# A change to a kernel

A Trainium2 kernel in raw Bass. Each change is traced through the code before it is run; then its result is given, and at the end why.

## The inputs

From the reference program:

~~~python
D_MODEL = 1024
BATCH = 1
SEQ = 2048
DEPTH = 1
EPS = 1e-6
GLA_HEADS = 4
GLA_DK = 48
GLA_DV = 96
GLA_QK_WIDTH = GLA_HEADS * GLA_DK
GLA_WIDTH = GLA_HEADS * GLA_DV
GLA_RANK = 16
GLA_GATE_NORM = 16.0
GLA_CHUNK = 64
FOX_HEADS = 6
FOX_DH = 64
FOX_WIDTH = FOX_HEADS * FOX_DH
FOX_BLOCK = 128
MEM_LEN = 256
MEM_HEADS = 4
MEM_DH = 64
MEM_WIDTH = MEM_HEADS * MEM_DH
MIX_WIDTH = GLA_WIDTH + FOX_WIDTH + MEM_WIDTH
IN_SPLITS = (GLA_QK_WIDTH, GLA_QK_WIDTH, GLA_WIDTH, GLA_RANK, GLA_WIDTH,
             FOX_WIDTH, FOX_WIDTH, FOX_WIDTH, FOX_HEADS, FOX_WIDTH,
             MEM_WIDTH, MEM_WIDTH)
IN_COLS = sum(IN_SPLITS)
kernel_name = "hymba_gla_fox_memory_block"
_drawn_inputs = setup_inputs
def setup_inputs(seed: int = 0) -> dict:
    key = jax.random.key(seed)
    ks = jax.random.split(key, 14)
    f32 = jnp.float32
    nrm = lambda k, s: jax.random.normal(k, s, f32)
    return {
        "x": nrm(ks[0], (BATCH, SEQ, D_MODEL)),
        "mem": nrm(ks[1], (BATCH, MEM_LEN, D_MODEL)),
        "norm_g": 1.0 + 0.02 * nrm(ks[2], (DEPTH, D_MODEL)),
        "w_in": nrm(ks[3], (DEPTH, D_MODEL, IN_COLS)) * D_MODEL ** -0.5,
        "w_alpha_up": nrm(ks[4], (DEPTH, GLA_RANK, GLA_QK_WIDTH)) * GLA_RANK ** -0.5,
        "b_alpha": 0.1 * nrm(ks[5], (DEPTH, GLA_QK_WIDTH)),
        "b_forget": 2.0 + 0.5 * nrm(ks[6], (DEPTH, FOX_HEADS)),
        "gla_norm_g": 1.0 + 0.02 * nrm(ks[7], (DEPTH, GLA_DV)),
        "mem_norm_g": 1.0 + 0.02 * nrm(ks[8], (DEPTH, D_MODEL)),
        "w_mem_kv": nrm(ks[9], (DEPTH, D_MODEL, 2 * MEM_WIDTH)) * D_MODEL ** -0.5,
        "w_out": nrm(ks[10], (DEPTH, MIX_WIDTH, D_MODEL)) * MIX_WIDTH ** -0.5,
        "final_norm_g": 1.0 + 0.02 * nrm(ks[11], (D_MODEL,)),
    }
def setup_inputs(seed=0):
    import zlib
    import numpy as np
    out = dict(_drawn_inputs(seed))
    spreads = {}
    factors = {'norm_g': 3.728,
     'b_alpha': 3.483,
     'gla_norm_g': 8.0,
     'mem_norm_g': 8.0,
     'final_norm_g': 2.829}
    for name, (base, spread) in spreads.items():
        noise = np.random.default_rng([zlib.crc32(name.encode()), seed]).standard_normal(out[name].shape)
        drawn = base * np.exp(spread * noise) if base else spread * noise
        out[name] = __import__('jax').numpy.asarray(drawn.astype(out[name].dtype))
    for name, factor in factors.items():
        out[name] = (out[name] * factor).astype(out[name].dtype)
    return out
~~~

## The kernel

This version passes the check below. Parts that the changes do not touch are left out, as marked.

~~~python
import concourse.bass as bass
from concourse import mybir
from contextlib import ExitStack
F32 = mybir.dt.float32
F32R = mybir.dt.float32r
BF16 = mybir.dt.bfloat16
ALU = mybir.AluOpType
ACT = mybir.ActivationFunctionType
AX = mybir.AxisListType
P = 128
D = 1024
T = 2048
M = 256
# ... lines 14 to 16 left out
CH = 512
NCH = T // CH
GLA_H, GLA_DK, GLA_DV, GLA_R, GLA_C, GLA_GATE = 4, 48, 96, 16, 64, 16.0
FOX_H, DH = 6, 64
# ... lines 21 to 24 left out
NSPLIT, NGATE, NRAW = 8, 8, 6
# ... lines 26 to 29 left out
HI, LO = 0, 1
# ... lines 31 to 35 left out
        self.split = dram("scr_split", [NSPLIT, 2, P, T], F32)
# ... lines 37 to 45 left out
class Pools:
# ... lines 47 to 54 left out
    def sb(self, name, shape, dt=F32, side="left"):
        return self.ctx.enter_context(self.nc.sbuf_tensor(f"{self.tag}_{name}", shape, dt, side=side))
    def ps(self, name, shape, dt=F32):
        return self.ctx.enter_context(self.nc.psum_tensor(f"{self.tag}_{name}", shape, dt))
    def sem(self, name):
        if self.cleared is None:
            return self.ctx.enter_context(self.nc.semaphore(f"{self.tag}_{name}"))
        sem = self.nc.alloc_semaphore(f"{self.tag}_{name}")
# ... lines 63 to 68 left out
        self.ident = k.sb("ident", [P, P])
# ... lines 70 to 90 left out
def memory_keys_values(nc, scr, consts, tokens, mem, mem_norm_g, w_mem_kv):
    ident = consts.ident
# ... lines 93 to 97 left out
    with ctx:
# ... lines 99 to 110 left out
        transposed, hi_done, lo_done, w_hi, w_lo, k_done, v_done, ev_hi, ev_lo, stored = map(
# ... lines 112 to 117 left out
        with nc.Block() as block:
            @block.sync
            def _(sp):
# ... lines 121 to 138 left out
            def _(act):
# ... lines 140 to 166 left out
            def _(dve):
# ... lines 168 to 199 left out
            def _(pool):
# ... lines 201 to 213 left out
            def _(pe):
# ... lines 215 to 243 left out
        self.nc, self.scr, self.ident, self.norm_g, self.w_tok = nc, scr, ident, norm_g, w_tok
# ... lines 245 to 321 left out
def project_tokens(nc, scr, tk, hT, fglr, w_cols):
# ... lines 323 to 325 left out
    with ctx:
# ... lines 327 to 329 left out
        (kept_hi, kept_lo, multiplied, v_hi, v_lo, v_stored0, v_stored1, pool_goes, act_goes) = map(
            k.sem, "kept_hi kept_lo multiplied v_hi v_lo v_stored0 v_stored1 pool_goes act_goes".split())
# ... lines 332 to 340 left out
        with nc.Block() as block:
            @block.sync
            def _(sp):
# ... lines 344 to 365 left out
            def _(act):
# ... lines 367 to 390 left out
            def _(dve):
# ... lines 392 to 404 left out
            def _(pool):
# ... lines 406 to 420 left out
            def _(pe):
# ... lines 422 to 461 left out
def columns_and_linear_attention(nc, scr, ident, gla_mask, opening, tk, hT, fglr, w_cols, b_forget, w_alpha_up, b_alpha,
# ... lines 463 to 469 left out
    GV = GLA_H * GLA_DV
    RING = 4
    PAIRS = 2
    QKW = GLA_H * GLA_DK
# ... lines 474 to 476 left out
    QT, MB = CH // P, M // P
# ... lines 478 to 480 left out
    with ctx:
# ... lines 482 to 493 left out
        with rows_ctx:
            kr = Pools(nc, rows_ctx, "rows")
            rT, a_full = kr.sb("rT", [FGLR, T]), kr.sb("a", [FOX_H, T])
            parts = [kr.sb(f"part{i}", [FOX_H, T], F32R) for i in (HI, LO)]
            rps = kr.ps("rps", [P, T])
# ... lines 499 to 505 left out
        with gla_ctx:
# ... lines 507 to 513 left out
            gate = [kg.sb(f"gate{s}", [P, 3, P]) for s in range(2)]
            kt, am = kg.sb("kt", [P, PAIRS * KR]), kg.sb("am", [P, GLA_H * P])
            S = [[kg.sb(f"S{r}{p}", [KR, W2]) for p in range(PAIRS)] for r in range(RING)]
            on, mx = kg.sb("on", [P, GV]), [kg.sb(f"mx{s}", [P, 3, P]) for s in range(2)]
            kps, aps, ops, ots = (kg.ps(n, [P, CH]) for n in ("kps", "aps", "ops", "ots"))
# ... lines 519 to 523 left out
        mgate, low, o = k.sb("mgate", [P, CH]), k.sb("low", [P, CH]), k.sb("o", [P, CH])
        pT = [[k.sb(f"pT{j}{i}", [P, CH], F32R) for i in (HI, LO)] for j in range(MB)]
        om = k.sb("om", [P, CH])
        mx2 = k.sb("mx2", [P, QT])
        nm, rsum, rinv = ([k.sb(f"{n}{s}", [P, QT]) for s in range(2)] for n in ("nm", "rsum", "rinv"))
# ... lines 529 to 553 left out
        cols_loaded, stored, m_stored = tk.cols_loaded, opening.stored, opening.memory_stored
        in_loaded, v_loaded, gate_loaded = (in_loaded0, in_loaded1), (v_loaded0, v_loaded1), (gate_loaded0, gate_loaded1)
# ... lines 556 to 559 left out
        with nc.Block() as block:
            @block.sync
            def _(sp):
                def load_inputs(n):
# ... lines 564 to 573 left out
                    for e in range(2):
                        rows = slice(HB * e, HB * e + GLA_DK)
                        for tile, r0 in ((q, 0), (kk_, QKW)):
                            src = scr.raw[r0:r0 + QKW, cols].rearrange("(p e r) t -> e r p t", p=PAIRS, e=2)[e]
                            sp.dma_start(tile[s][rows, :, :], src).then_inc(in_loaded[s], 16)
                def load_values(n):
                    if n >= 2:
                        sp.wait_ge(vT_done, n - 1)
                    src = scr.raw[2 * QKW:2 * QKW + GV, n * P:(n + 1) * P].rearrange("(j p) t -> p j t", p=P)
                    sp.dma_start(vc[n % 2][:, :, :], src).then_inc(v_loaded[n % 2], 16)
                def load_gate(n):
                    if n >= 2:
                        sp.wait_ge(mixed, n - 1)
                    if n % NCH == 0:
                        last = NCH * (NRAW + 2) + n // NCH
# ... lines 589 to 640 left out
                def open_first_head(n):
                    def send(dst, src):
                        sp.dma_start(dst.bitcast(F32), src).then_inc(opening.loaded, 16)
                    def split(tile, part):
                        return scr.split[tile, part, half(0), 0:CH]
# ... lines 646 to 729 left out
            def _(pe):
# ... lines 731 to 877 left out
            def _(act):
# ... lines 879 to 889 left out
                def exponentials(n):
# ... lines 891 to 894 left out
                    nc.scalar.activation(em[:, :, :], b[n % 2][:, :, :], ACT.Exp, scale=-gs).then_inc(em_done, 1)
                    act.wait_ge(tail_done, n + 1)
                    nc.scalar.activation(ee[:, :, :], tail[:, :, :], ACT.Exp, scale=gs).then_inc(ee_done, 1)
                    nc.scalar.activation(ep[:, :, :], b[n % 2][:, :, :], ACT.Exp, scale=gs).then_inc(ep_done, 1)
                def copy_values(n):
# ... lines 900 to 902 left out
                    nc.scalar.activation(vt[:, :], ots[:, 0:GV], ACT.Copy).then_inc(v_copied, 1)
                def copy_keys(n):
# ... lines 905 to 907 left out
                    nc.scalar.activation(kt[:, :], kps[:, 0:PAIRS * KR], ACT.Copy).then_inc(k_copied, 1)
# ... lines 909 to 917 left out
                def evacuate(u):
                    j, c = divmod(u, NCH)
                    s = u % 2
                    if CU.KINDS[j] == "split":
                        act.wait_ge(projected, u + 1)
                        act.wait_ge(stored[s], CU.sent_before(u))
                        nc.scalar.activation(stage[s][HI][:, :].bitcast(F32R), cps[s][:, :], ACT.Copy).then_inc(hi_done, 1)
                    elif CU.KINDS[j] == "gate":
                        act.wait_ge(projected, u + 1)
                        act.wait_ge(stored[s], CU.sent_before(u))
# ... lines 928 to 930 left out
                def memory_low(t):
# ... lines 932 to 935 left out
                    nc.scalar.activation(low[half(e), :], mops[t % 2][half(1 - e), :], ACT.Copy).then_inc(m_low, 1)
                def memory_high(t):
                    for j in range(MB):
# ... lines 939 to 941 left out
                        nc.scalar.activation(pT[j][HI][:, :], mtps[j][:, :], ACT.Copy).then_inc(m_pt_hi, 1)
# ... lines 943 to 956 left out
                nc.scalar.activation(rT[:, :], rps[0:FGLR, :], ACT.Copy).then_inc(rows_copied, 1)
# ... lines 958 to 960 left out
                nc.scalar.activation(a, a, ACT.Exp, scale=-1.0).then_inc(act_rows, 1)
# ... lines 962 to 987 left out
            def _(dve):
                def log_decays(g):
# ... lines 990 to 998 left out
                    nc.vector.tensor_tensor(la[:, :, :], la[:, :, :], zabs[:, :, :], ALU.subtract).then_inc(la_done, 1)
# ... lines 1000 to 1010 left out
                def decay_to_end(n):
# ... lines 1012 to 1015 left out
                    nc.vector.tensor_tensor(chunks(tail), bc[:, :, GLA_C - 1:GLA_C].to_broadcast([KR, 4, GLA_C]), bc,
                                            ALU.subtract).then_inc(tail_done, 1)
                def decayed_queries(n):
# ... lines 1019 to 1021 left out
                    nc.vector.scalar_tensor_tensor(qd[n % 2][:, :, :], q[n % 2][:, :, :], GLA_DK ** -0.5, ep[:, :, :],
                                                   ALU.mult, ALU.mult).then_inc(qd_done, 1)
# ... lines 1024 to 1031 left out
                def mask(n):
# ... lines 1033 to 1035 left out
                    nc.vector.tensor_tensor(am[:, :], aps[:, :], gla_mask[:, :, :].rearrange("p h t -> p (h t)"),
                                            ALU.mult).then_inc(masked, 1)
                def normalise(n):
                    dve.wait_ge(squared, GLA_H * (n + 1))
                    nc.vector.tensor_scalar(ms[:, :], ss[:, :], 1.0 / GLA_DV, EPS, ALU.mult, ALU.add).then_inc(ms_done, 1)
# ... lines 1041 to 1045 left out
                def advance_states(n):
# ... lines 1047 to 1050 left out
                    for e in range(2):
                        m = 2 * n + e
                        for p in range(PAIRS):
                            if m:
                                dve.wait_ge(state_done, 2 * PAIRS * (m - 1) + 2 * p + 2)
                            for h in range(2):
                                rows = slice(HB * h, HB * h + GLA_DK)
                                cols = slice(h * GLA_DV, (h + 1) * GLA_DV)
                                nc.vector.scalar_tensor_tensor(
# ... lines 1060 to 1062 left out
                                    ALU.mult, ALU.add).then_inc(state_done, 1)
                def gated(n):
# ... lines 1065 to 1068 left out
                    nc.vector.tensor_tensor(mx[n % 2][:, :, :], ots[:, 0:3 * P].rearrange("p (j t) -> p j t", t=P),
                                            gate[n % 2][:, :, :], ALU.mult).then_inc(mixed, 1)
                def evacuate(u):
                    j, c = divmod(u, NCH)
                    s = u % 2
                    if CU.KINDS[j] == "split":
# ... lines 1075 to 1077 left out
                        nc.vector.tensor_tensor(stage[s][LO][:, :].bitcast(F32R), cps[s][:, :], stage[s][HI][:, :],
                                                ALU.subtract).then_inc(evacuated, 1)
                    elif CU.KINDS[j] == "raw":
                        dve.wait_ge(projected, u + 1)
                        if u >= 2:
                            dve.wait_ge(stored[s], CU.sent_before(u))
# ... lines 1084 to 1091 left out
                def memory_low_part(t, j):
                    dve.wait_ge(m_pt_hi, MB * t + j + 1)
                    nc.vector.tensor_tensor(pT[j][LO][:, :], mtps[j][:, :], pT[j][HI][:, :].bitcast(F32), ALU.subtract
                                            ).then_inc(m_pt_lo, 1)
                def memory_maxima(t, n):
# ... lines 1097 to 1101 left out
                    nc.vector.tensor_scalar(nm[t % 2][:, tiles], mx2[:, tiles], -MSCALE, None, ALU.mult
                                            ).then_inc(m_maxed, 1)
                def memory_invert(t):
                    dve.wait_ge(m_expd, QT * (t + 1))
                    if t >= 2:
                        dve.wait_ge(m_normed, QT * (t - 1))
                    nc.vector.reciprocal(rinv[t % 2][:, :], rsum[t % 2][:, :]).then_inc(m_inverted, 1)
                def forget_sums():
                    dve.wait_ge(act_rows, 3)
                    nc.vector.scalar_tensor_tensor(f, f, 0.0, a, ALU.min, ALU.subtract).then_inc(dve_rows, 1)
# ... lines 1112 to 1114 left out
                    nc.vector.tensor_tensor_scan(f, f, a, 0.0, ALU.add, ALU.max).then_inc(dve_rows, 1)
                dve.wait_ge(rows_copied, 1)
                dve.wait_ge(bias_loaded, 16)
                nc.vector.tensor_scalar(f, f, bf[:, 0:1], None, ALU.add).then_inc(dve_rows, 1)
                for u in range(CU.UNITS):
# ... lines 1120 to 1124 left out
                    if n is not None:
# ... lines 1126 to 1132 left out
                        else:
                            if 0 <= n < NS:
                                advance_states(n)
                            if n >= 1:
                                gated(n - 1)
# ... lines 1138 to 1152 left out
            def _(pool):
                def split(j):
                    s = j % 2
                    pool.wait_ge(cols_loaded[s], 16 * (j // 2 + 1))
                    if j >= 2:
                        pool.wait_ge(projected, NCH * (j - 1))
                    nc.gpsimd.tensor_scalar(w[s][HI][:, :, :], w_raw[s][:, :, :], 1.0, 1.0, ALU.mult, ALU.mult
                                            ).then_inc(w_hi, 1)
                    pool.wait_ge(w_hi, j + 1)
                    nc.gpsimd.tensor_tensor(w[s][LO][:, :, :], w_raw[s][:, :, :], w[s][HI][:, :, :].bitcast(F32),
                                            ALU.subtract).then_inc(w_lo, 1)
                def forget_rows():
# ... lines 1165 to 1167 left out
                    nc.gpsimd.tensor_scalar(f, f, float(R), 1.0, ALU.mult, ALU.mult).then_inc(pool_rows, 1)
                    pool.wait_ge(pool_rows, 1)
                    nc.gpsimd.tensor_copy(parts[HI][:, :], f).then_inc(pool_rows, 1)
                    pool.wait_ge(pool_rows, 2)
                    nc.gpsimd.tensor_tensor(parts[LO][:, :], f, parts[HI][:, :].bitcast(F32), ALU.subtract
                                            ).then_inc(pool_rows, 1)
                    pool.wait_ge(pool_rows, 3)
                    for i in (HI, LO):
                        pool.dma_start(scr.crow[i], parts[i][:, :].bitcast(F32)).then_inc(rows_stored, 16)
                    pool.wait_ge(rows_stored, 48)
                    for i in (HI, LO):
                        nc.gpsimd.tensor_scalar(parts[i][:, :], parts[i][:, :].bitcast(F32), -1.0, 1.0,
                                                ALU.mult, ALU.mult).then_inc(pool_rows, 1)
                    pool.wait_ge(pool_rows, 5)
                    for i in (HI, LO):
                        pool.dma_start(scr.crow[2 + i], parts[i][:, :].bitcast(F32)).then_inc(rows_stored, 16)
# ... lines 1184 to 1203 left out
                def gates(n):
                    if n == 0:
                        pool.wait_ge(gn_loaded, 16 * 6)
                    pool.wait_ge(gate_loaded[n % 2], 16 * (n // 2 + 1))
                    for j in range(3):
                        nc.gpsimd.tensor_scalar(gate[n % 2][:, j, :], gate[n % 2][:, j, :], gn[:, j:j + 1], 1.0,
                                                ALU.mult, ALU.mult).then_inc(gate_ready, 1)
                def decayed_keys(n):
# ... lines 1212 to 1215 left out
                    nc.gpsimd.tensor_tensor(kd[:, :, :], kk_[n % 2][:, :, :], em[:, :, :], ALU.mult).then_inc(k_decayed, 1)
                    pool.wait_ge(ee_done, n + 1)
                    nc.gpsimd.tensor_tensor(kte[:, :, :], kk_[n % 2][:, :, :], ee[:, :, :], ALU.mult).then_inc(k_decayed, 1)
# ... lines 1219 to 1222 left out
                    nc.gpsimd.tensor_copy(dec[n % 2][:, :, :].rearrange("r p n -> r (p n)").unsqueeze(2),
                                          ep[:, :, :].rearrange("r p (n c) -> r (p n) c", c=GLA_C)[:, :, GLA_C - 1:GLA_C]
                                          ).then_inc(prep_done, 1)
                def fill_opening():
                    pool.wait_ge(w_lo, NCOL)
                    pool.wait_ge(m_normed, QT * (CU.turn_at(CU.UNITS - 7, -2) + 1))
# ... lines 1229 to 1241 left out
                def memory_norm(t):
                    pool.wait_ge(m_inverted, t + 1)
                    for i in range(QT):
                        nc.gpsimd.tensor_scalar(prob[t % 2][:, i, :], prob[t % 2][:, i, :], rinv[t % 2][:, i:i + 1], 1.0,
                                                ALU.mult, ALU.mult).then_inc(m_normed, 1)
                def memory_output(n):
# ... lines 1248 to 1251 left out
                    nc.gpsimd.tensor_tensor(om[:, :], o[:, :], mgate[:, :], ALU.mult).then_inc(m_gated, 1)
                split(0)
                pool.dma_start(bf[:, :], b_forget.rearrange("a h -> h a")).then_inc(bias_loaded, 16)
                split(1)
# ... lines 1256 to 1261 left out
                for u in range(CU.UNITS):
                    j, c = divmod(u, NCH)
                    if c == 0 and j >= 1 and j + 1 < NCOL:
                        split(j + 1)
# ... lines 1266 to 1287 left out
class Ring:
    def __init__(self, it, per):
        self.it, self.per = it, per
    def at(self, n):
        return self.it * self.per + n
class Opening:
    TILES = ("qa", "qb", "ka", "kb", "v")
    LOADS = 9
    def __init__(self, nc, ctx):
# ... lines 1297 to 1299 left out
        self.zeroed, self.filled, self.loaded = k.sem("zeroed"), k.sem("filled"), k.sem("loaded")
        self.raw_weights = [nc.alloc_sbuf_tensor_at(f"open_raw{s}", [P, D], F32, offset=base + 4 * D * s) for s in range(2)]
        self.stored, self.memory_stored = [k.sem(f"stored{s}") for s in range(2)], k.sem("memory_stored")
# ... lines 1303 to 1306 left out
class Head:
    def __init__(self, nc, ctx, scr, e, opening=None):
# ... lines 1309 to 1314 left out
        self.zeroed, self.filled = k.sem("zeroed"), k.sem("filled")
        self.loaded = [k.sem("loaded")] if opening is None else (
            [opening.loaded] + [k.sem(f"loaded{g}") for g in range(1, NCH)])
# ... lines 1318 to 1328 left out
        zeroed, filled, before = self.zeroed, self.filled, c0 - self.n0
# ... lines 1330 to 1334 left out
    def send(self, eng, piece, dst, src):
        eng.dma_start(dst.bitcast(F32), src).then_inc(self.loaded[piece], 16)
    def source(self, tile, part, c0, n):
        rows = slice(DH * self.e, DH * (self.e + 1))
        return self.scr.split[bass.ds(tile, 1), part, rows, c0 * CH:(c0 + n) * CH].rearrange("a p t -> (a p) t")
# ... lines 1340 to 1364 left out
def forgetting_attention(nc, scr, ident, ident_b, mask, opening, first, weights_out):
# ... lines 1366 to 1368 left out
    QT = CH // P
# ... lines 1370 to 1381 left out
    with ctx:
        k = Pools(nc, ctx, "fox")
        second = Head(nc, ctx, scr, 1)
        heads = (first, second)
        prob = [k.sb(f"prob{b}", [P, QT, T]) for b in range(2)]
        pT = [[k.sb(f"pT{b}{i}", [P, CH], F32R) for i in (HI, LO)] for b in range(PT)]
        nmax = [k.sb(f"nmax{b}", [P, CH // P, 4]) for b in range(2)]
# ... lines 1389 to 1407 stand in the diff
        n_turns = len(turns)
        def at_turn(t):
            return (sum(len(list(score_units(*x))) for x in turns[:t]),
                    sum(len(list(key_units(*x))) for x in turns[:t]))
        def plan(t, last):
            units = list(key_units(*turns[t]))
            ahead = [] if last and t + 1 == n_turns else list(score_units(*turns[(t + 1) % n_turns]))
            done, tiles, out = 0, 0, []
            for m in range(len(units)):
                upto = min(len(ahead), -(-len(ahead) * (m + 1) * 4 // (3 * len(units))))
                ready = (done if m + 1 < len(units) else upto) * QT // len(ahead) if ahead else 0
                out.append((units[m], list(range(done, upto)), list(range(tiles, ready))))
                done, tiles = upto, ready
            return ahead, out
        def ends(t, m):
            return t >= 1 and m == 3
        def rounds(eng, round_):
            with eng.Fori(0, ROUNDS - 1) as r:
                round_(r, False)
            round_(ROUNDS - 1, True)
        with nc.Block() as block:
            @block.sync
            def _(sp):
# ... lines 1431 to 1437 stand in the diff
                first.load_keys(sp, 0, 1, 1)
                first.load_values(sp, 0, 1, 1)
                load_gate(0, 0)
                for g in range(2, NCH):
                    first.load_queries(sp, 0, g, g)
                    first.load_keys(sp, 0, g, g)
# ... lines 1444 to 1452 left out
                for s in range(2):
                    sp.wait_ge(opening.stored[s], ColumnUnits.sent_before(ColumnUnits.UNITS + s))
                sp.wait_ge(opening.memory_stored, 8 * ColumnUnits.TURNS)
                def round_(r, last):
                    for t, (e, g) in enumerate(turns):
                        if last and t == NG + 2:
                            for b in range(2):
                                sp.wait_ge(stored[b], 16 * (r * (n_turns // 2) + (NG + 2 - b) // 2))
                            weights_out.load_mix(sp, 0)
                            weights_out.load_mix(sp, 1)
                            for kk in range(weights_out.OWN, MIX_T):
                                weights_out.load(sp, kk)
                        sp.wait_ge(gated, r * n_turns + t + 1)
# ... lines 1466 to 1472 stand in the diff
                            load_gate(r + 1, t + 2 - n_turns)
                        if not last and t + 2 in (n_turns // 2, n_turns):
                            sp.wait_ge(scored, r * n_scores + at_turn(t + 2)[0])
                            sp.sem_inc(sp_goes, 1)
                            if e == 0:
                                for g in range(NCH):
# ... lines 1479 to 1481 left out
                        if not last and t + 1 in (n_turns // 2, n_turns):
# ... lines 1483 to 1489 left out
            def _(pe):
                def round_(r, last, prologue=False):
                    S, K, G, E = Ring(r, n_scores), Ring(r, n_keys), Ring(r, n_turns), Ring(r, QT * n_turns)
                    def scores(u, n):
# ... lines 1494 to 1498 left out
                        if n >= 2:
                            pe.wait_ge(negated, S.at(n - 1))
# ... lines 1501 to 1510 left out
                    def transposes(u, n, t, q0):
                        e, g, j, i0 = u
                        pe.wait_ge(pt_lo, K.at(n - 2 if n >= 3 else 0))
                        for i in range(i0, QT):
                            if q0:
                                pe.wait_ge(expd, E.at(QT * t + i + 1))
                            mm = nc.tensor.transpose(tps[n % 3][:, i * P:(i + 1) * P],
                                                     prob[t % 2][:, i, j * P:(j + 1) * P], ident[:, :])
                        mm.then_inc(transposed, 1)
                    def weigh(u, n, t, first, last):
                        e, g, j, i0 = u
                        if first:
                            pe.wait_ge(added, G.at(max(t - 1, 0)))
                        for i in (HI, LO):
                            if i == HI:
                                pe.wait_ge(pt_hi, K.at(n + 1))
                            else:
                                pe.wait_ge(pt_lo, K.at(n + 1))
                            mm = nc.tensor.matmul(ops[t % 2][:, i0 * P:CH], heads[e].value(j), pT[n % PT][i][:, i0 * P:CH],
                                                  start=(first and i == HI), stop=(last and i == LO),
# ... lines 1531 to 1542 stand in the diff
                            scores(u, n)
                        return
                    waiting = []
                    for t in range(n_turns):
                        k0, s1 = at_turn(t)[1], at_turn(t + 1)[0]
                        ahead, steps = plan(t, last)
                        for m, (u, made, _) in enumerate(steps):
# ... lines 1550 to 1555 left out
                            if ends(t, m):
# ... lines 1557 to 1563 left out
            def _(act):
                def round_(r, last, prologue=False):
                    K, G, E = Ring(r, n_keys), Ring(r, n_turns), Ring(r, QT * n_turns)
                    def exponentials(t, i):
                        w = keys_of(turns[t % n_turns][1]) - (CH - P * (i + 1))
                        act.wait_ge(maxed, E.at(QT * t + i + 1))
                        nc.scalar.activation(prob[t % 2][:, i, 0:w], prob[t % 2][:, i, 0:w], ACT.Exp,
                                             bias=nm[t % 2][:, i:i + 1], scale=-1.0,
                                             accum_out=rsum[t % 2][:, i:i + 1]).then_inc(expd, 1)
                    def pt_high(u, n):
                        e, g, j, i0 = u
                        act.wait_ge(transposed, K.at(n + 1))
                        act.wait_ge(weighed, K.at(max(n - PT + 1, 0)))
                        nc.scalar.activation(pT[n % PT][HI][:, i0 * P:CH], tps[n % 3][:, i0 * P:CH], ACT.Copy
                                             ).then_inc(pt_hi, 1)
# ... lines 1579 to 1588 stand in the diff
                        return
                    for t in range(n_turns):
                        k0 = at_turn(t)[1]
                        for m, (u, _, tiles) in enumerate(plan(t, last)[1]):
                            pt_high(u, k0 + m)
                            for i in tiles:
                                exponentials(t + 1, i)
                            if ends(t, m):
# ... lines 1597 to 1602 left out
                for s in range(2):
                    act.wait_ge(opening.stored[s], ColumnUnits.sent_before(ColumnUnits.UNITS + s))
# ... lines 1605 to 1607 left out
            def _(dve):
                def round_(r, last, prologue=False):
                    S, K, G, E = Ring(r, n_scores), Ring(r, n_keys), Ring(r, n_turns), Ring(r, QT * n_turns)
                    def negate(u, n, t):
                        e, g, i, c, w = u
                        dve.wait_ge(scored, S.at(n + 1))
                        if t >= 1 and i == 0 and c == 0:
                            dve.wait_ge(transposed, K.at(at_turn(t - 1)[1]))
                        nc.vector.tensor_scalar(prob[t % 2][:, i, c * CH:c * CH + w], sps[n % 2][:, 0:w], -SCALE, None,
                                                ALU.mult, ALU.min, accum_out=nmax[t % 2][:, i, c:c + 1]
                                                ).then_inc(negated, 1)
                        if c == g:
                            dve.wait_ge(negated, S.at(n + 1))
                            nc.vector.tensor_reduce(nm[t % 2][:, i:i + 1], nmax[t % 2][:, i, 0:c + 1], AX.X, ALU.min
                                                    ).then_inc(maxed, 1)
                    def pt_low(u, n):
                        e, g, j, i0 = u
                        dve.wait_ge(pt_hi, K.at(n + 1))
                        nc.vector.tensor_tensor(pT[n % PT][LO][:, i0 * P:CH], tps[n % 3][:, i0 * P:CH],
                                                pT[n % PT][HI][:, i0 * P:CH].bitcast(F32), ALU.subtract
# ... lines 1628 to 1639 stand in the diff
                            negate(u, n, 0)
                        return
                    for t in range(n_turns):
                        k0, s1 = at_turn(t)[1], at_turn(t + 1)[0]
                        ahead, steps = plan(t, last)
                        invert(t)
                        for m, (u, made, _) in enumerate(steps):
# ... lines 1647 to 1649 left out
                            if ends(t, m):
                                add(t - 1)
                    add(n_turns - 1)
                round_(0, False, prologue=True)
                rounds(dve, round_)
            @block.gpsimd
            def _(pool):
                for g in range(1, NCH):
                    first.fill(pool, g, 1)
# ... lines 1659 to 1681 stand in the diff
class OutWeights:
    OWN = 3
    ORDER = [4 * g + a for g in reversed(range(NCH)) for a in range(TT // NCH)]
    def __init__(self, nc, ctx, scr, w_out, final_norm_g):
        self.nc, self.scr, self.w_out, self.final_norm_g = nc, scr, w_out, final_norm_g
        k = Pools(nc, ctx, "outw")
# ... lines 1688 to 1690 left out
        self.loaded, self.g_loaded = [k.sem(f"loaded{kk}") for kk in range(MIX_T)], k.sem("g_loaded")
        self.mix_loaded = [k.sem(f"mix_loaded{s}") for s in range(2)]
        self.heads_stored = [k.sem(f"heads_stored{s}") for s in range(2)]
# ... lines 1694 to 1705 left out
def project_out(nc, out, x, weights, head_stores):
# ... lines 1707 to 1712 left out
    with ctx:
# ... lines 1714 to 1720 left out
        names = ("w_hi w_lo mix_hi mix_lo x_loaded0 x_loaded1 projected added "
                 "squared summed mean_done filled rstd_done normed stored0 stored1").split()
        (w_hi, w_lo, mix_hi, mix_lo, x_loaded0, x_loaded1, projected, added,
         squared, summed, mean_done, filled, rstd_done, normed, stored0, stored1) = map(k.sem, names)
        w_loaded, mix_loaded = weights.loaded, weights.mix_loaded
        x_loaded, stored = (x_loaded0, x_loaded1), (stored0, stored1)
        def parts(n):
            return [slice(CH * c, CH * (c + 1)) for c in range(NC)] if n == LAST else [slice(0, D)]
        with nc.Block() as block:
            @block.sync
            def _(sp):
# ... lines 1732 to 1737 left out
                for n in range(2, TT):
                    sp.wait_ge(mix_lo, n - 1)
                    weights.load_mix(sp, n)
                    sp.wait_ge(added, n - 1)
                    load_x(n)
            @block.tensor
            def _(pe):
                for t in range(TT):
                    if t >= 2:
                        pe.wait_ge(added, t - 1)
# ... lines 1748 to 1750 left out
                    for group in columns:
                        for kk in range(MIX_T):
                            for n, (a, b) in enumerate(PASSES):
# ... lines 1754 to 1763 left out
            def _(dve):
                def mix_low(n):
                    s = n % 2
                    dve.wait_ge(mix_hi, n + 1)
                    nc.vector.tensor_tensor(mix[s][LO][:, :, :], mix_raw[s][:, :, :], mix[s][HI][:, :, :].bitcast(F32),
                                            ALU.subtract).then_inc(mix_lo, 1)
                for kk in range(MIX_T):
                    dve.wait_ge(w_hi, kk + 1)
                    nc.vector.tensor_tensor(w[LO][:, kk, :], w_raw[kk][:, :], w[HI][:, kk, :].bitcast(F32),
                                            ALU.subtract).then_inc(w_lo, 1)
# ... lines 1774 to 1776 left out
                for n in range(TT):
                    s = n % 2
                    dve.wait_ge(x_loaded[s], 16 * (n // 2 + 1))
                    for i, cols in enumerate(parts(n)):
                        dve.wait_ge(projected, n + i + 1)
                        nc.vector.tensor_tensor(y[s][:, cols], yps[s][:, :, :].rearrange("p c n -> p (c n)")[:, cols],
                                                xin[s][:, cols], ALU.add).then_inc(added, 1)
                    dve.wait_ge(squared, n + len(parts(n)))
                    if n == LAST:
                        nc.vector.tensor_tensor(st[:, 0:1], st[:, 0:1], st[:, 4:5], ALU.add).then_inc(summed, 1)
                        dve.wait_ge(summed, 1)
                    nc.vector.tensor_scalar(st[:, 1:2], st[:, 0:1], 1.0 / D, EPS, ALU.mult, ALU.add
                                            ).then_inc(mean_done, 1)
                    dve.wait_ge(rstd_done, n + 1)
                    if n >= 2:
                        dve.wait_ge(stored[s], 16 * (n // 2))
                    for cols in parts(n):
                        nc.vector.scalar_tensor_tensor(o[s][:, cols], y[s][:, cols], st[:, 3:4], g[:, cols], ALU.mult,
                                                       ALU.mult).then_inc(normed, 1)
# ... lines 1796 to 1798 left out
            def _(pool):
                def mix_high(n):
# ... lines 1801 to 1804 left out
                    nc.gpsimd.tensor_scalar(mix[s][HI][:, :, :], mix_raw[s][:, :, :], 1.0, 1.0, ALU.mult, ALU.mult
# ... lines 1806 to 1816 left out
            def _(act):
                for kk in range(MIX_T):
                    act.wait_ge(w_loaded[kk], 16)
                    nc.scalar.activation(w[HI][:, kk, :], w_raw[kk][:, :], ACT.Copy).then_inc(w_hi, 1)
                for n in range(TT):
                    s = n % 2
                    for i, cols in enumerate(parts(n)):
                        act.wait_ge(added, n + i + 1)
                        nc.scalar.activation(junk[:, cols], y[s][:, cols], ACT.Square, accum_out=st[:, 4 * i:4 * i + 1]
                                             ).then_inc(squared, 1)
                    for i, cols in enumerate(parts(n)):
                        act.wait_ge(normed, n + i + 1)
                        act.dma_start(out_t[ORDER[n]][:, cols], o[s][:, cols]).then_inc(stored[s], 16)
                act.wait_ge(stored[0], 16 * (TT // 2))
                act.wait_ge(stored[1], 16 * (TT // 2 + 1))
def hymba_block(nc, out, x, mem, norm_g, w_cols, w_tok, w_alpha_up, b_alpha, b_forget, gla_norm_g, mem_norm_g,
# ... lines 1833 to 1835 left out
    with ctx:
        consts = Constants(nc, ctx)
        ident, ident_b, fox_mask, gla_mask = consts.ident, consts.ident_b, consts.fox_mask, consts.gla_mask
        opening = Opening(nc, ctx)
        h_ctx = ExitStack()
        with h_ctx:
            steps_ctx = ExitStack()
            with steps_ctx:
                tokens = TokenStage(nc, h_ctx, steps_ctx, scr, ident, x, norm_g, w_tok, opening)
# ... lines 1845 to 1849 left out
            columns_and_linear_attention(nc, scr, ident, gla_mask, opening, tokens, hT, fglr, w_cols, b_forget,
# ... lines 1851 to 1854 left out
        head_stores = forgetting_attention(nc, scr, ident, ident_b, fox_mask, opening, head, weights_out)
# ... lines 1856 to 1884 left out
~~~

## The check

Each version is built for the chip and then run in the instruction-level simulator with its race detector on. The run must end, and the outputs must be finite and agree with the reference within bounds. A version can fail by a data race, a semaphore race, a deadlock, NaN or inf, wrong values, a read of memory that it has not written, or a refusal by the build. The simulator fills memory that was never written with NaN and refuses most reads of bytes that still belong to an earlier tile.

## Change 1, to the kernel above

~~~diff
--- before.py
+++ after.py
@@ -1389,19 +1389,21 @@
         nm = [k.sb(f"nm{b}", [P, CH // P]) for b in range(2)]
         rsum = [k.sb(f"rsum{b}", [P, CH // P]) for b in range(2)]
         rinv = [k.sb(f"rinv{b}", [P, CH // P]) for b in range(2)]
-        gate = [k.sb(f"gate{b}", [DH, CH]) for b in range(2)]
-        low = k.sb("low", [DH, CH])
-        scale = [k.sb(f"scale{b}", [DH, CH]) for b in range(2)]
-        o = [k.sb(f"o{b}", [DH, CH]) for b in range(2)]
-        om = [k.sb(f"om{b}", [DH, CH]) for b in range(2)]
+        ones = k.sb("ones", [P, P], F32R)
+        rparts = [[k.sb(f"rpart{b}{i}", [P, CH // P], F32R) for i in (HI, LO)] for b in range(2)]
+        diag = [[k.sb(f"diag{b}{i}", [P, CH // P, P], F32R) for i in (HI, LO)] for b in range(2)]
+        gate_t, low_t, scale_t, o_t, om_t = (k.sb(n, [P, CH]) for n in "gate low scale o om".split())
+        gate, low, scale, o, om = ([x[DH * b:DH * (b + 1), :] for b in range(2)]
+                                   for x in (gate_t, low_t, scale_t, o_t, om_t))
         sps = [k.ps(f"sps{b}", [P, CH]) for b in range(2)]
         tps = [k.ps(f"tps{b}", [P, CH]) for b in range(3)]
         ops = [k.ps(f"ops{b}", [P, CH]) for b in range(2)]
         rps = k.ps("rps", [P, CH])
         names = ("pool_goes gate_scaled gate_loaded0 gate_loaded1 scored negated maxed expd transposed pt_hi pt_lo "
-                 "weighed inverted spread low_done added scaled gated sp_goes").split()
+                 "weighed inverted ones_made rinv_hi rinv_lo diag_done spread low_done added scaled gated sp_goes").split()
         (pool_goes, gate_scaled, gate_loaded0, gate_loaded1, scored, negated, maxed, expd, transposed, pt_hi, pt_lo,
-         weighed, inverted, spread, low_done, added, scaled, gated, sp_goes) = map(k.sem, names)
+         weighed, inverted, ones_made, rinv_hi, rinv_lo, diag_done, spread, low_done, added, scaled, gated,
+         sp_goes) = map(k.sem, names)
         gate_loaded, stored = (gate_loaded0, gate_loaded1), weights_out.heads_stored
         n_scores = sum(len(list(score_units(*t))) for t in turns)
         n_keys = sum(len(list(key_units(*t))) for t in turns)
@@ -1431,7 +1433,7 @@
                 def load_gate(r, t):
                     e, g = turns[t]
                     src = scr.gates[bass.ds(r + 3, 1), DH * e:DH * (e + 1), g * CH:(g + 1) * CH]
-                    sp.dma_start(gate[t % 2][:, :], src.rearrange("a p t -> (a p) t")).then_inc(gate_loaded[t % 2], 16)
+                    sp.dma_start(gate[t % 2], src.rearrange("a p t -> (a p) t")).then_inc(gate_loaded[t % 2], 16)
                 for s in range(2):
                     sp.wait_ge(opening.stored[s], ColumnUnits.sent_before(NCH * (ColumnUnits.FIRST_SPLIT + 6) + s))
                 first.load_queries(sp, 0, 1, 1)
@@ -1466,7 +1468,7 @@
                         sp.sem_inc(sp_goes, 1)
                         dst = scr.mix[4 * g:4 * g + 4, DH * e:DH * (e + 1), bass.ds(r + 3, 1), :]
                         sp.dma_start(dst.rearrange("a p b t -> p a (b t)"),
-                                     om[t % 2][:, :].rearrange("p (a t) -> p a t", t=P)).then_inc(stored[t % 2], 16)
+                                     om[t % 2].rearrange("p (a t) -> p a t", t=P)).then_inc(stored[t % 2], 16)
                         if t + 2 < n_turns:
                             load_gate(r, t + 2)
                         elif not last:
@@ -1531,12 +1533,11 @@
                                                   skip_group_check=True)
                         mm.then_inc(weighed, 1)
                     def spread_sums(t):
-                        pe.wait_ge(inverted, G.at(t + 1))
+                        pe.wait_ge(diag_done, G.at(t + 1))
                         pe.wait_ge(scaled, G.at(t))
-                        for i in range(4):
-                            mm = nc.tensor.matmul(rps[0:DH, i * P:(i + 1) * P],
-                                                  rinv[t % 2][:, i:i + 1].to_broadcast([P, DH]), ident[:, :],
-                                                  start=True, stop=True)
+                        for i in (HI, LO):
+                            mm = nc.tensor.matmul(rps[:, :], ones[:, :], diag[t % 2][i][:, :, :].rearrange("p i q -> p (i q)"),
+                                                  start=(i == HI), stop=(i == LO))
                         mm.then_inc(spread, 1)
                     if prologue:
                         for n, u in enumerate(score_units(*turns[0])):
@@ -1579,10 +1580,11 @@
                     def low_half(t):
                         act.wait_ge(weighed, K.at(at_turn(t + 1)[1]))
                         act.wait_ge(added, G.at(t))
-                        nc.scalar.activation(low[:, :], ops[t % 2][DH:P, :], ACT.Copy).then_inc(low_done, 1)
+                        nc.scalar.activation(low[t % 2], ops[t % 2][DH * (1 - t % 2):DH * (2 - t % 2), :], ACT.Copy
+                                             ).then_inc(low_done, 1)
                         act.wait_ge(spread, G.at(t + 1))
                         act.wait_ge(gated, G.at(max(t - 1, 0)))
-                        nc.scalar.activation(scale[t % 2][:, :], rps[0:DH, :], ACT.Copy).then_inc(scaled, 1)
+                        nc.scalar.activation(scale[t % 2], rps[DH * (t % 2):DH * (t % 2 + 1), :], ACT.Copy).then_inc(scaled, 1)
                     if prologue:
                         for i in range(QT):
                             exponentials(0, i)
@@ -1628,12 +1630,12 @@
                                                 ).then_inc(pt_lo, 1)
                     def invert(t):
                         dve.wait_ge(expd, E.at(QT * (t + 1)))
-                        dve.wait_ge(spread, G.at(max(t - 1, 0)))
+                        dve.wait_ge(rinv_lo, G.at(max(t - 1, 0)))
                         nc.vector.reciprocal(rinv[t % 2][:, :], rsum[t % 2][:, :]).then_inc(inverted, 1)
                     def add(t):
                         dve.wait_ge(low_done, G.at(t + 1))
                         dve.wait_ge(gated, G.at(max(t - 1, 0)))
-                        nc.vector.tensor_tensor(o[t % 2][:, :], ops[t % 2][0:DH, :], low[:, :], ALU.add
+                        nc.vector.tensor_tensor(o[t % 2], ops[t % 2][DH * (t % 2):DH * (t % 2 + 1), :], low[t % 2], ALU.add
                                                 ).then_inc(added, 1)
                     if prologue:
                         for n, u in enumerate(score_units(*turns[0])):
@@ -1659,23 +1661,43 @@
                 second.fill(pool, 0, NCH)
                 pool.wait_ge(first.filled, 2 * (NCH - 1))
                 pool.wait_ge(second.filled, 2)
+                pool.memset(ones[:, :].bitcast(F32), 1.0).then_inc(ones_made, 1)
+                pool.wait_ge(ones_made, 1)
                 def round_(r, last):
                     G = Ring(r, n_turns)
+                    def diagonals(t):
+                        parts, sums = rparts[t % 2], rinv[t % 2]
+                        pool.wait_ge(inverted, G.at(t + 1))
+                        pool.wait_ge(spread, G.at(max(t - 1, 0)))
+                        pool.wait_ge(gated, G.at(max(t - 1, 0)))
+                        pool.sem_inc(pool_goes, 1)
+                        nc.gpsimd.tensor_copy(parts[HI][:, :], sums[:, :]).then_inc(rinv_hi, 1)
+                        pool.wait_ge(rinv_hi, G.at(t + 1))
+                        pool.sem_inc(pool_goes, 1)
+                        nc.gpsimd.tensor_tensor(parts[LO][:, :], sums[:, :], parts[HI][:, :].bitcast(F32), ALU.subtract
+                                                ).then_inc(rinv_lo, 1)
+                        pool.wait_ge(rinv_lo, G.at(t + 1))
+                        pool.sem_inc(pool_goes, 1)
+                        for i in (HI, LO):
+                            mm = nc.gpsimd.tensor_tensor(
+                                diag[t % 2][i][:, :, :], ident[:, :].unsqueeze(1).to_broadcast([P, QT, P]),
+                                parts[i][:, :].bitcast(F32).unsqueeze(2).to_broadcast([P, QT, P]), ALU.mult)
+                        mm.then_inc(diag_done, 1)
                     def gated_output(t):
                         b = t % 2
                         pool.wait_ge(gate_loaded[b], 16 * (r * (n_turns // 2) + t // 2 + 1))
                         pool.wait_ge(scaled, G.at(t + 1))
-                        nc.gpsimd.tensor_tensor(gate[b][:, :], scale[b][:, :], gate[b][:, :], ALU.mult
+                        nc.gpsimd.tensor_tensor(gate[b], scale[b], gate[b], ALU.mult
                                                 ).then_inc(gate_scaled, 1)
                         pool.wait_ge(gate_scaled, G.at(t + 1))
                         pool.wait_ge(added, G.at(t + 1))
                         pool.wait_ge(stored[b], 16 * (r * (n_turns // 2) + t // 2))
                         pool.sem_inc(pool_goes, 1)
-                        nc.gpsimd.tensor_tensor(om[b][:, :], o[b][:, :], gate[b][:, :], ALU.mult).then_inc(gated, 1)
+                        nc.gpsimd.tensor_tensor(om[b], o[b], gate[b], ALU.mult).then_inc(gated, 1)
                     for t in range(n_turns):
-                        for m, (u, _, _) in enumerate(plan(t, last)[1]):
-                            if ends(t, m):
-                                gated_output(t - 1)
+                        if t:
+                            gated_output(t - 1)
+                        diagonals(t)
                     gated_output(n_turns - 1)
                 rounds(pool, round_)
     return 8 * ROUNDS * n_turns
~~~

### Trace

1. Hunks in order.
- H1: `gate, low, scale, o, om` become halves (partitions 0-63, 64-127) of five [128,512] tiles. New: `ones` F32R [128,128], `rparts` F32R [128,4] x4, `diag` F32R [128,4,128] x4, semaphores `ones_made rinv_hi rinv_lo diag_done`.
- H2, H3: the gate load and the `om` store use the slices.
- H4: `spread_sums` waits on `diag_done`; two accumulating matmuls `ones` x `diag` fill all of `rps`.
- H5: `low_half` picks the `ops` and `rps` halves by t%2.
- H6: `invert` waits on `rinv_lo` instead of `spread`; `add` picks halves by t%2.
- H7: Pool memsets `ones`, gains `diagonals(t)`, and runs `gated_output(t-1)`, then `diagonals(t)`.

2. Values. `diag[p,i,q] = ident[p,q] * part[p,i]`. With `ones` as stationary operand, `rps[m, i*128+q]` = sum over p = `part[q,i]`; HI plus LO gives `rinv[q,i]` on all 128 partitions. The old form gave `rinv[q,i]` on 64 partitions, so both halves now hold the right numbers. The output is 512 fp32 columns, one bank, with start on HI only. The halves: b=0 adds `ops[0:64]` to `low` copied from `ops[64:128]`; b=1 adds `ops[64:128]` to `low` copied from `ops[0:64]`. The sum is symmetric. In `add` and `gated_output` every operand now starts at 64*b, so start partitions agree.

3. Space, bytes per partition. Before: gate 4096, low 2048, scale 4096, o 4096, om 4096 = 18432. After: five tiles 10240, ones 512, rparts 64, diag 8192 = 19008. Growth is 576 B plus padding; the total cannot be formed from the printed lines.

4. Deadlock? Let N = n_turns. PE and ACT presumably call `spread_sums(t-1)` and `low_half(t-1)` at `ends(t, m)` (m = 3); those bodies are left out. Chain for turn 0: DVE `invert(0)` needs expd ≥ 4 (prologue) and rinv_lo ≥ 0, giving inverted = 1. Pool `diagonals(0)` needs inverted ≥ 1, spread ≥ 0, gated ≥ 0, giving diag_done = 1. PE `spread_sums(0)` in turn 1 gives spread = 1, ACT scaled = 1, DVE added = 1, Pool `gated_output(0)` gated = 1, then `diagonals(1)` needs inverted ≥ 2, which `invert(1)` gave at the start of turn 1 (rinv_lo ≥ 0). Middle: `invert(5)` needs rinv_lo ≥ 4 from `diagonals(3)`, which precedes `gated_output(3)` on Pool and depends only on turn ≤ 3 work. End: `diagonals(N-1)` follows `gated_output(N-2)`, then spread N, scaled N, added N, `gated_output(N-1)`. In round r ≥ 1, t = 0 and 1 wait for G.at(0) = rN, which the previous round's tail supplies without needing the new round. is mended thus: The chain closes without a cycle.

5. `rinv[b]` overwrite. `invert(t)` waits `rinv_lo ≥ G.at(t-1)`: the LO subtraction of turn t-2 is done, and it ran after `pool.wait_ge(rinv_hi, ...)`, so both readers have finished. PE no longer reads `rinv`, so the dropped `spread` wait guarded nothing else there.

6. `diag[b]` and `rparts[b]`. `diagonals(t)` waits `spread ≥ G.at(t-1)`: PE's reads of turn t-2 are complete, and that implies diag_done of t-2, hence the reads of `rparts`. The two `diag` products write different tiles; only the second increments `diag_done`. The Trainium skill (GPSIMD Engine Reference) says each core serves its own 16 partitions of every instruction, and instructions go through per-core FIFO order, so the second finishing on all cores covers the first. The same single increment covers PE's read of `diag[b][HI]`. The race detector's treatment of this is not printed.

7. `ones`. Written once, `pool.wait_ge(ones_made, 1)` precedes every `diagonals`, and PE reads only after `diag_done ≥ 1`. Written before first read. `ident` comes from the constants as before.

8. `low[b]`, `scale[b]`, `rps`, `ops`. `low[b]` write at t waits `added ≥ G.at(t)`, stronger than needed. `scale[b]` waits `gated ≥ G.at(t-1)`, unchanged. `rps` is rewritten after `scaled ≥ G.at(t)` and read after `spread ≥ G.at(t+1)`. ACT reads `ops[b]` before `low_done`, DVE after it, so the bank has one engine at a time. The halves of one tile are disjoint partitions: a DMA into `gate[0]` and Pool work on `gate[1]` share no byte.

9. Pool neighbours. `diagonals(t)` uses full-partition tiles that `gated_output` does not touch. `gated_output` keeps all its waits. `pool_goes` now rises four times per turn rather than once; no wait on it appears in the printed lines of this function, and the lines left out here belong to SP, PE, ACT and DVE loops. It reads as a separator between waits.

10. Semaphore race in the loop? Each new semaphore has one producer, an engine instruction, and waits at exact counts. `rinv_hi` and `rinv_lo` are waited on by Pool before the next increment is issued. DVE's wait on `rinv_lo` is a lower bound with in-order increments, so the value G.at(t-1) can be met only by turn t-2's subtraction.

11. Operand legality. Both matmul operands are F32R, `ones` [128,128] stationary and `diag` a contiguous [128,512] moving operand, output fp32 PSUM from partition 0. Pool touches SBUF only. `diag` is written by a Pool `tensor_tensor` with F32R output, and `parts[HI]` by `tensor_copy` into F32R, so these producers round. `ones` differs: `pool.memset(ones[:, :].bitcast(F32), 1.0)` writes it as plain F32 and PE consumes it as F32R. Elsewhere some compute writes meant for PE go out as F32R (`stage[s][HI][:, :].bitcast(F32R)`), while DMA loads fill F32R tiles through `dst.bitcast(F32)`. Whether the builder refuses an F32 memset feeding an F32R matmul, the Trainium skill does not say; `Head.fill` and the zeroing lines, which would show a precedent, are left out. The value 1.0 is exact in either format. The broadcasts `unsqueeze(1).to_broadcast` and `unsqueeze(2).to_broadcast` keep dim 0 as partitions and use step 0 in free dims only, both inputs starting at partition 0.

12. Precision. `ident` entries are 0 or 1, so rounding `diag` HI is exact. `rsum ≥ 1` since the row maximum contributes exp(0), so `rinv` is finite and 0 x part gives no NaN.

13. Weighing. No printed line produces a certain fault. The remaining risks are a build refusal (the F32-bitcast memset of `ones`, a tight SBUF total, four more semaphores) and the detector's view of the single `diag_done` increment. The riskiest new access is Pool's rewrite of `diag[t % 2]` under PE's read of turn t-2, closed by `pool.wait_ge(spread, G.at(max(t - 1, 0)))`. The forecast is a pass.

Verdict before the run: it passes the check (chance of passing: 66 in 100).

### Result

The version failed with a data race.

~~~text
RaceCondition: Serialization hazard (Pool instruction with Q7 core 0 reading SBUF partitions 64-79 then Pool instruction with Q7 core 4 reading SBUF partitions 64-79): the earlier instruction is Pool instruction #356 and engine Pool is only synchronized with Pool instructions through #355 when the current instruction issues; two Q7 cores both reading, or both writing, the same 16 SBUF partitions at the same time can corrupt data and hang the Pool engine (seen on trn2 hardware). Make the Pool engine wait for the earlier instruction's completion before it issues the current one.
Earlier instruction:
I-12431 :  PL TensorTensor out=[dt.float32@fox_om_set+32768:[[512, 64], [1, 512]]] in=[dt.float32@fox_o_set+32768:[[512, 64], [1, 512]], dt.float32@fox_gate_set+32768:[[512, 64], [1, 512]]] op=AluOpType.mult  update:S[fox_gated]++1
Current instruction:
I-12438 :  PL TensorCopy out=[dt.float32r@fox_rpart00_set:[[4, 128], [1, 4]]] in=[dt.float32@fox_rinv0_set:[[4, 128], [1, 4]]]  update:S[fox_rinv_hi]++1
~~~

## Trying a fix

The message pairs two Pool instructions. The earlier, #356, is the `om[b]` multiply of `gated_output` with b = 1: offset 32768 = 64*512, so core 0 serves partitions 64-79. The current one is `tensor_copy` into `parts[HI]` from `rinv0`, 128 partitions from 0, so core 4 serves 64-79. Change 1 created the upper-half operand and placed `diagonals(t)` directly after `gated_output(t - 1)`. For even t >= 2 that multiply raises `gated` to G.at(t), but `diagonals(t)` waits only for G.at(t - 1), so the multiply may still run. The repair must wait for its completion; raising the existing wait does so. The reverse order, `diagonals(t)` before `gated_output(t)`, is closed through `diag_done`, `spread` and `scaled`; at t = 0 the wait already counts everything.

~~~diff
--- before.py
+++ after.py
@@ -1670,5 +1670,5 @@
                         pool.wait_ge(inverted, G.at(t + 1))
                         pool.wait_ge(spread, G.at(max(t - 1, 0)))
-                        pool.wait_ge(gated, G.at(max(t - 1, 0)))
+                        pool.wait_ge(gated, G.at(t))
                         pool.sem_inc(pool_goes, 1)
                         nc.gpsimd.tensor_copy(parts[HI][:, :], sums[:, :]).then_inc(rinv_hi, 1)
~~~

Waiting for G.at(t) includes the increment of `gated_output(t - 1)`, so every core has finished before the copy issues. That increment comes from Pool's own earlier instruction, whose needs precede `diagonals(t)`, so no cycle arises; at t = 0 the value is unchanged. No space or count changes. The left-out lines and later Pool work could still hide a second fault, but the first upper-half turn evidently passed in both directions before this message. A pass is likely. Chance of passing: 88 in 100.

The patched version passed the check.

The pass confirms that waiting for the product of the turn before cures the reported overlap; the patched version was not run on a chip. It gives up only the overlap of that product with the copy on Pool; at odd t, where both start at partition 0, the overlap was harmless. The forecast's "passed in both directions" is false: before the message the upper half had passed only as `diagonals(1)` before `gated_output(1)`; the failing pair was the other direction. No other printed place needs the mend.

## Why change 1 failed

The rule is the message's: two Q7 cores may not both read, or both write, the same 16 partitions at once. The kernel before the change was protected because its `[DH, CH]` tiles all started at partition 0 and its Pool loop held no 128-partition instruction.

The Trainium skill (GPSIMD Engine Reference) warns that consecutive Pool instructions are no barrier between cores. On trn2 such an overlap has been seen to corrupt data and hang the engine; whether the cores meet depends on timing, and this version was not run on a chip.

The trace in hindsight. Step 9 went wrong: "`diagonals(t)` uses full-partition tiles that `gated_output` does not touch." The tiles are indeed different; the false part is the assumption that Pool neighbours on different tiles need no ordering. Step 4 counted `pool.wait_ge(gated, G.at(max(t - 1, 0)))` in `diagonals` only for deadlock and only where it asks for `G.at(0)`; no step asked which Pool instruction it orders. `diagonals` touches nothing that `gated` guards, so the wait can only order Pool's own instructions, and at t = 2 it asks 1 where 2 is needed. The slices `x[DH * b:DH * (b + 1), :]` showed a Pool instruction starting at partition 64 directly before one starting at 0.

Step 6 took each core's 16 partitions as the same for every instruction; by the message that is false for a start at 64. Its conclusion on `diag` holds: the second product finishing on all cores covers the first. The sums in step 3 (18432, 19008, 576) recount correctly. Step 13's "No printed line produces a certain fault" was false, since the printed waits leave the copy unordered after the multiply at even t >= 2, and its "riskiest new access", the rewrite of `diag`, was not the one that failed. The F32 memset of `ones` and the single `diag_done` increment, which it named as risks, stand unchanged in the patched version, which passed.

To carry over. When a change lets Pool instructions with different start partitions follow one another, work out from each start which core serves which 16 partitions. Where different cores would both read, or both write, the same 16 partitions, check that the later instruction is ordered after the completion of the earlier one, even where they share no tile. Evaluate each such wait at a concrete turn against the issue order.
